# A change to a kernel

A Trainium2 kernel in Tile. Each change is traced through the code before it is run; then its result is given, and at the end why.

## The inputs

From the reference program:

~~~python
D_MODEL = 2048
BATCH = 1
SEQ = 256
DEPTH = 1
DEC_BATCH = 1
DEC_SEQ = 64
PAST_LEN = 512
CHUNK = 64
N_META = 16
META_PAD = (-N_META) % CHUNK
CONV_K = 4
EPS = 1e-6
SSD_D_INNER = D_MODEL
SSD_HEAD_DIM = 64
SSD_HEADS = SSD_D_INNER // SSD_HEAD_DIM
SSD_GROUPS = 4
SSD_HPG = SSD_HEADS // SSD_GROUPS
SSD_STATE = 128
SSD_CONV_CH = SSD_D_INNER + 2 * SSD_GROUPS * SSD_STATE
GDN_HEADS = 16
GDN_HEAD_DIM = D_MODEL // GDN_HEADS
GDN_WIDTH = GDN_HEADS * GDN_HEAD_DIM
GDN_CONV_CH = 3 * GDN_WIDTH
MIX_WIDTH = SSD_D_INNER + GDN_WIDTH
D_FF = 4 * D_MODEL
SPLITS = (SSD_D_INNER, SSD_CONV_CH, SSD_HEADS, GDN_CONV_CH, GDN_WIDTH, GDN_HEADS, GDN_HEADS, D_MODEL, D_MODEL)
IN_COLS = sum(SPLITS)
SPLIT_IDX = tuple(int(v) for v in np.cumsum(SPLITS)[:-1])
kernel_name = "hybrid_ssd_gdn_streaming_step"
_first_inputs = setup_inputs
_narrow_inputs = setup_inputs
~~~

The reference program's inputs, by name, type and shape:

~~~text
x_prompt: float32 [1, 256, 2048]
x_sample: float32 [1, 64, 2048]
state_ssd_conv: float32 [1, 1, 3, 3072]
state_ssd: float32 [1, 1, 32, 64, 128]
state_gdn_conv: float32 [1, 1, 3, 6144]
state_gdn: float32 [1, 1, 16, 128, 128]
meta_tokens: float32 [16, 2048]
norm_mix_w: float32 [1, 2048]
w_in: float32 [1, 2048, 17472]
ssd_conv_w: float32 [1, 4, 3072]
ssd_conv_b: float32 [1, 3072]
ssd_dt_bias: float32 [1, 32]
ssd_a_log: float32 [1, 32]
ssd_d: float32 [1, 32]
ssd_norm_w: float32 [1, 2048]
gdn_conv_w: float32 [1, 4, 6144]
gdn_dt_bias: float32 [1, 16]
gdn_a_log: float32 [1, 16]
gdn_norm_w: float32 [1, 128]
w_out: float32 [1, 4096, 2048]
norm_mlp_w: float32 [1, 2048]
w_up: float32 [1, 2048, 8192]
w_down: float32 [1, 8192, 2048]
norm_f_w: float32 [2048]
~~~

## The kernel

This version passes the check below. Parts that the changes do not touch are left out, as marked.

~~~python
from contextlib import ExitStack
import concourse.bass as bass
import concourse.tile as tile
from concourse import mybir
from concourse.masks import make_identity
from concourse._compat import with_exitstack
F32 = mybir.dt.float32
F32R = mybir.dt.float32r
AF = mybir.ActivationFunctionType
ALU = mybir.AluOpType
AX = mybir.AxisListType
P = 128
D = 2048
KD = D // P
NMETA = 16
NPR = 256
NSA = 64
NLATE = NMETA - 4
NT = NMETA + NPR + NSA
NO = NPR + NSA
DFF = 4 * D
EPS = 1e-6
NEG = -1e30
BS = 32
C_ZA, C_X, C_B, C_C, C_DT = 0, 2048, 4096, 4608, 5120
C_Q, C_K, C_V, C_ZB = 5152, 7200, 9248, 11296
C_BETA, C_A, C_GA, C_GB = 13344, 13360, 13376, 15424
CH_LO = (0, 80, 208)
CH_N = (80, 128, 128)
L_LO = (16, 80, 208)
L_N = (64, 128, 128)
X_N = (96, 128, 128)
O_LO = (0, 64, 192)
@with_exitstack
def tile_hybrid_step(ctx: ExitStack, tc: tile.TileContext, i: dict, o: dict):
    nc = tc.nc
    PSUM = bass.MemoryType.PSUM
    const = ctx.enter_context(tc.tile_pool(name="const", bufs=1))
    keep = ctx.enter_context(tc.tile_pool(name="keep", bufs=1))
    wpool = ctx.enter_context(tc.tile_pool(name="wpool", bufs=2))
    dpool = ctx.enter_context(tc.tile_pool(name="dpool", bufs=1, space=bass.MemoryType.DRAM))
    psb = ctx.enter_context(tc.tile_pool(name="psb", bufs=4, space=PSUM))
    pss = ctx.enter_context(tc.tile_pool(name="pss", bufs=4, space=PSUM))
    def scr(name):
        return pss.tile([P, 512], F32, tag="sc", name=name)
    def mm(out, lhsT, rhs, start=True, stop=True, **kw):
        nc.tensor.matmul(out, lhsT=lhsT, rhs=rhs, start=start, stop=stop, **kw)
    def act(out, in_, func=AF.Copy, **kw):
        nc.scalar.activation(out=out, in_=in_, func=func, **kw)
    def tt(eng, out, a, b, op):
        eng.tensor_tensor(out=out, in0=a, in1=b, op=op)
    def stt(out, a, s, b, op0, op1):
        nc.vector.scalar_tensor_tensor(out=out, in0=a, scalar=s, in1=b, op0=op0, op1=op1)
    V, G = nc.vector, nc.gpsimd
    MUL, ADD, SUB = ALU.mult, ALU.add, ALU.subtract
    ctx.enter_context(tc.manual_schedule(engines={mybir.EngineType.PE}))
    ident = const.tile([P, P], F32, name="ident")
    make_identity(nc, ident)
    ones = const.tile([P, P], F32, name="ones")
    G.memset(ones, 1.0)
    half_pow = const.tile([P, 4], F32, name="half_pow")
    G.memset(half_pow, 0.5)
    nhalf_pow = const.tile([P, 4], F32, name="nhalf_pow")
    G.memset(nhalf_pow, -0.5)
    def transp(out, in_):
        n = in_.shape[0]
        nc.tensor.transpose(out, in_, ident[:n, :n])
    tri = const.tile([P, P], F32, name="tri")
    trib = const.tile([P, P], F32, name="trib")
    def masks():
        G.affine_select(out=tri, in_=ones, pattern=[[1, P]], compare_op=ALU.is_ge, fill=0.0, base=0, channel_multiplier=-1)
        G.tensor_copy(trib, tri)
        G.memset(trib[:64, 64:], 0.0)
    def new_u(name):
        return (keep.tile([P, KD, NT], F32R, tag="uh", name=name + "h"),
                keep.tile([P, KD, NT], F32R, tag="ul", name=name + "l"))
    uh, ul = new_u("u")
    acc = keep.tile([P, KD, NO], F32, name="acc")
    par = const.tile([P, 73], F32, name="par")
    cwa = const.tile([P, 4, 24], F32, name="cwa")
    cwb = const.tile([P, 4, 48], F32, name="cwb")
    sta = const.tile([P, 3, 24], F32, name="sta")
    stb = const.tile([P, 3, 48], F32, name="stb")
    dvec = const.tile([P, 16], F32, name="dvec")
    cso = const.tile([P, 6, 72], F32, name="cso")
    acs = const.tile([P, 3, 48], F32, name="acs")
    wdec = const.tile([P, 3, 48], F32, name="wdec")
    wd = const.tile([P, 3, 32], F32, name="wd")
    dt = const.tile([P, 3, 32], F32, name="dt")
    beta = const.tile([P, 3, 16], F32, name="beta")
    neg_eg = const.tile([P, 3, 16], F32, name="neg_eg")
    etot = const.tile([P, 3, 48], F32, name="etot")
    NM, SN, NP_, CB_, GN = 0, 16, 32, 48, 72
    rowd = dpool.tile([2, 48, NT], F32, name="rowd")
    xTd = dpool.tile([KD, P, NO], F32, name="xTd")
    hAd = dpool.tile([KD, P, NO], F32, name="hAd")
    DG = P * P + P
    aD = [dpool.tile([3, 4, DG], F32, name=f"aD{n}") for n in range(2)]
    uD = [dpool.tile([3, 4, DG], F32, name=f"uD{n}") for n in range(2)]
    uTD = [dpool.tile([3, 4, P // BS, BS, BS], F32, name=f"uTD{n}") for n in range(2)]
    def whole(t, c, n=P):
        return t[c, :, :P * P].rearrange("h (s t) -> s h t", t=P)[:n, :, :n]
    def diag(t):
        r = t.rearrange("c h (b r) -> (c h b) r", r=BS * P + BS)
        return r[:, :BS * P].rearrange("q (s t) -> q s t", t=P)[:, :, :BS]
    win, wout, wup, wdn = i["w_in"][0], i["w_out"][0], i["w_up"][0], i["w_down"][0]
    NQ = 4
    stream, raws, split = [], {}, {}
    def plan(srcs, nk):
        for c in range(nk // 4):
            stream.append([(c0, w[c * 512:(c + 1) * 512, :]) for c0, w in srcs])
    def plan_proj(c0):
        plan([(0, win[:, c0:c0 + 256])], KD)
    def plan_out(r0):
        for b in range(8):
            plan([(0, wout[r0:r0 + 512, b * 256:(b + 1) * 256])], 4)
    def plan_ssd(g):
        for b in range(2):
            plan_proj(C_X + g * 512 + b * 256)
        plan([(0, win[:, C_B + g * P:C_B + (g + 1) * P]), (P, win[:, C_C + g * P:C_C + (g + 1) * P])], KD)
        for b in range(2):
            plan_proj(C_ZA + g * 512 + b * 256)
    def plan_gdn(g):
        for c0 in (C_K, C_Q, C_V, C_ZB):
            for b in range(2):
                plan_proj(c0 + g * 512 + b * 256)
    plan_ssd(0)
    plan_ssd(1)
# ... lines 129 to 146 left out
    for q in range(NQ):
        for b in range(8):
            plan([(0, wup[:, q * 2048 + b * 256:q * 2048 + (b + 1) * 256])], KD)
        for b in range(8):
            plan([(0, wdn[q * 2048:(q + 1) * 2048, b * 256:(b + 1) * 256])], 16)
    def wload(n):
        if n >= len(stream) or n in raws:
            return
        raw = wpool.tile([P, 4, 256], F32, tag="raw", name="raw", bufs=3)
        for c0, src in stream[n]:
            nc.sync.dma_start(raw[:, :, c0:c0 + src.shape[1]], src.rearrange("(k p) c -> p k c", p=P))
        raws[n] = raw
    def wsplit(n):
        if n >= len(stream) or n in split:
            return
        wload(n)
        hi = wpool.tile([P, 4, 256], F32R, tag="hi", name="hi", bufs=3)
        act(hi, raws[n])
        lo = wpool.tile([P, 4, 256], F32R, tag="lo", name="lo", bufs=3)
        tt(G if n == 3 else V, lo, raws[n], hi.bitcast(F32), SUB)
        split[n] = hi, lo
    used, hold = [0], [len(stream)]
    def block(nk, mov, n0s, n1):
        pt = [psb.tile([P, 512], F32, tag="big", name="pbig") for _ in range(2)]
        nch = nk // 4
        for c in range(nch):
            n = used[0]
            used[0] += 1
            wload(n + 3)
            for m in range(n, n + 3):
                if m < hold[0]:
                    wsplit(m)
            hi, lo = split[n]
            order = [(j, k) for k in range(4) for j in range(2)] if n < KD // 4 else [(j, k) for j in range(2) for k in range(4)]
            for j, k in order:
                n0, w = n0s[j], slice(j * P, (j + 1) * P)
                ps = pt[j][:, :n1 - n0]
                xh, xl = mov(c * 4 + k)
                first, last = c == 0 and k == 0, c == nch - 1 and k == 3
                mm(ps, hi[:, k, w], xh[:, n0:n1], first, False)
                rest = ((hi, xl), (lo, xh))[::-1 if n < KD // 4 else 1]
                for m, (a, x) in enumerate(rest):
                    mm(ps, a[:, k, w], x[:, n0:n1], False, last and m == 1)
                if not (last and j):
                    yield 3 * (n1 - n0 + 5) / 2400.0
        return pt
    def run(main, side=None):
        t = 0.0
        for w in main:
            t -= w
            while side is not None and t <= 0.0:
                d = next(side, None)
                if d is None:
                    side = None
                else:
                    t = max(t, -0.5) + d
        for _ in side or ():
            pass
    def umov(k):
        return uh[:, k, :], ul[:, k, :]
    def proj(n0=0, n1=None):
        return (yield from block(KD, umov, (n0, n0 if n1 is None else n1), NT))
    front = ctx.enter_context(ExitStack())
    start = ExitStack()
    fpool = front.enter_context(tc.tile_pool(name="fpool", bufs=1))
    NPRE, NC_, LAG = 2, 4, 8
    pre = [fpool.tile([P, 6 + NT], F32, name=f"pre{n}") for n in range(NPRE)]
# ... lines 214 to 216 left out
    cpool = front.enter_context(tc.tile_pool(name="cpool", bufs=1))
    sp0 = start.enter_context(tc.tile_pool(name="sp0", bufs=1))
    blk = sp0.tile([P, P], F32, name="blk")
    halfm = sp0.tile([P, 2, P], F32, name="halfm")
    tok = sp0.tile([P, 3, 64], F32, name="tok")
    zero = sp0.tile([P, 4 * DG // P], F32, name="zero")
# ... lines 223 to 229 left out
    for t in (tok, zero, acs):
        G.memset(t, 0.0)
    xctx = ExitStack()
    xp = xctx.enter_context(tc.tile_pool(name="xp", bufs=1))
    xs = []
    segs = [[(0, "meta", 0, 16), (16, "pr", 0, 96)], [(0, "pr", 96, 112)], [(0, "pr", 208, 48), (48, "sa", 0, 64)]]
    src = {"meta": i["meta_tokens"], "pr": i["x_prompt"][0], "sa": i["x_sample"][0]}
    def load_x(n):
        for p0, s, r0, nr in segs[n]:
            nc.sync.dma_start(xs[n][p0:p0 + nr, :], src[s][r0:r0 + nr, :])
    for n in range(3):
        xs.append(xp.tile([112, D], F32, name=f"x{n}"))
    load_x(0)
    load_x(1)
    prow = sp0.tile([73, P], F32, name="prow")
    for r0, name, nr in ((NM, "norm_mix_w", 16), (SN, "ssd_norm_w", 16), (NP_, "norm_mlp_w", 16), (CB_, "ssd_conv_b", 24), (GN, "gdn_norm_w", 1)):
        nc.sync.dma_start(prow[r0:r0 + nr, :], i[name][0].rearrange("(t c) -> t c", c=P))
    load_x(2)
    warm = sp0.tile([P, 1], F32, name="warm")
    act(warm, ones[:, 0:1], AF.Square)
    def load_cols(dst, row, n):
        ps = scr("pcol")
        transp(ps[:, :n], row[:n, :])
        V.tensor_copy(dst, ps[:, :n])
    xT = [cpool.tile([P, 4, NT], F32, tag=t, name="xT", bufs=b) for t, b in (("q", 2), ("k", 2), ("v", 1))]
    xT.append(sp0.tile([P, 4, NT], F32, name="xT3"))
    junk = acc.rearrange("p k n -> p (k n)")[:112, :]
    ssx = sp0.tile([112, 4], F32, name="ssx")
    rsx = sp0.tile([112, 3], F32, name="rsx")
    dgx = sp0.tile([112, 3, 112], F32, name="dgx")
    rbx = sp0.tile([P, NT], F32, name="rbx")
    HD = D // 2
    def sumsq(f, x, d0, n):
        d = junk[:, d0:d0 + x.shape[1]]
        if f is act:
            act(d, x, AF.Square, accum_out=ssx[:, n:n + 1])
        else:
            V.scalar_tensor_tensor(out=d, in0=x, scalar=1.0, in1=x, op0=MUL, op1=MUL, accum_out=ssx[:, n:n + 1])
    def flip(n, k):
        ps = scr("pu").rearrange("p (k t) -> p k t", k=4)[:, :, :112]
        for m in range(4):
            transp(ps[:, m, :], xs[n][:, (k + m) * P:(k + m + 1) * P])
        return xT[k // 4][:, :, n * 112:(n + 1) * 112], ps
    def root(n):
        r = rsx[:, n:n + 1]
        V.tensor_scalar(out=r, in0=ssx[:, n:n + 1], scalar1=1.0 / D, scalar2=EPS, op0=MUL, op1=ADD)
        tt(G, r, r, nhalf_pow[:112, 0:1], ALU.pow)
    def spread_d(n):
        V.tensor_scalar(out=dgx[:, n, :], in0=ident[:112, :112], scalar1=rsx[:, n:n + 1], scalar2=None, op0=MUL)
    manual = ExitStack()
    manual.enter_context(tc.manual_schedule())
    pw_ = scr("pwarm")
    for n in range(8):
        mm(pw_[:, :P], ident, ident)
    prx = psb.tile([P, 512], F32, tag="big", name="prx")
    sumsq(act, xs[0], 0, 0)
    for k in range(0, KD, 4):
        (V.tensor_copy if k < 8 else act)(*flip(0, k))
    root(0)
    sumsq(V, xs[1], D, 1)
    for k in range(0, KD, 4):
        act(*flip(1, k))
    root(1)
    load_cols(par, prow, 73)
    for n in range(3):
        wload(n)
    sumsq(act, xs[2][:, :HD], 0, 2)
    sumsq(V, xs[2][:, HD:], D, 3)
    tt(V, ssx[:, 2:3], ssx[:, 2:3], ssx[:, 3:4], ADD)
    root(2)
    spread_d(0)
    spread_d(1)
    act(*flip(2, 0))
    late = [flip(2, k) for k in (4, 8, 12)]
    spread_d(2)
    wsplit(0)
    for n in range(3):
        mm(prx[:, n * 112:(n + 1) * 112], ones[:112, :], dgx[:, n, :])
    act(rbx, prx[:, :NT])
    for a in late:
        act(*a)
    xctx.close()
    sp = start.enter_context(tc.tile_pool(name="sp", bufs=1))
    ut = {}
    def u_scale(k):
        ut[k] = sp0.tile([P, NT], F32, tag="ut", name="ut", bufs=6)
        tt(G if k % 2 else V, ut[k], xT[k // 4][:, k % 4, :], rbx, MUL)
    def u_split(k):
        t, w = ut.pop(k), par[:, NM + k:NM + k + 1]
        act(uh[:, k, :], t, AF.Copy, scale=w)
        stt(ul[:, k, :], t, w, uh[:, k, :].bitcast(F32), MUL, SUB)
    def ctile(tag, name, bufs):
        return cpool.tile([P, 4, NT], F32, tag=tag, name=name, bufs=bufs)
    def ftile(name):
        return fpool.tile([P, 340], F32, tag="c", name=name, bufs=NC_)[:, :NO]
    def conv(ps, ti, w, ct, bias, st, dst, n0=0):
        t = pre[npre[0] % NPRE]
        npre[0] += 1
        act(t[:, 3 + n0:275], ps[:, 0:272 - n0])
        act(t[:, 278:342], ps[:, 272 - n0:336 - n0])
        G.tensor_copy(t[:, 275:278], st)
        G.tensor_copy(cso[:, 0:3, ti], t[:, 272:275])
        G.tensor_copy(cso[:, 3:6, ti], t[:, 339:342])
        c = fpool.tile([P, 340], F32, tag="c", name="c", bufs=NC_)
        if bias is None:
            act(c[:, n0:339], t[:, n0:339], AF.Copy, scale=w[:, 0, ct:ct + 1])
        else:
            act(c[:, n0:339], t[:, n0:339], AF.Identity, scale=w[:, 0, ct:ct + 1], bias=bias)
        for k in range(1, 4):
            stt(c[:, n0:339], t[:, n0 + k:k + 339], w[:, k, ct:ct + 1], c[:, n0:339], MUL, ADD)
        m0 = NMETA if n0 else 0
        act(dst[:, m0:272], c[:, m0:272], AF.Silu)
        act(dst[:, 272:336], c[:, 275:339], AF.Silu)
    def conv_a(ps, ct, dst, n0=0):
        conv(ps, ct, cwa, ct, par[:, CB_ + ct:CB_ + ct + 1], sta[:, :, ct], dst, n0)
    def conv_b(ps, ct, dst, n0=0):
        conv(ps, 24 + ct, cwb, ct, None, stb[:, :, ct], dst, n0)
    def proj_ssd(g):
        x4 = ctile("q", "x4", 2)
        bc = ctile("k", "bc", 2)
        z4 = cpool.tile([P, 4, NO], F32, tag="z", name="z4", bufs=1)
        for b in range(2):
            pt = yield from proj()
            for j in range(2):
                conv_a(pt[j], g * 4 + b * 2 + j, x4[:, b * 2 + j, :])
        pt = yield from proj(0, NLATE)
        conv_a(pt[0], 16 + g, bc[:, 0, :])
        conv_a(pt[1], 20 + g, bc[:, 1, :], NLATE)
        for b in range(2):
            pt = yield from proj(NMETA)
            for j in range(2):
                act(z4[:, b * 2 + j, :], pt[j][:, :NO], AF.Silu)
        return x4, bc, z4
    def proj_gdn(g):
        ts = [ctile("q", "q4", 2), ctile("k", "k4", 2), ctile("v", "v4", 1)]
        z4 = cpool.tile([P, 4, NO], F32, tag="z", name="z4", bufs=1)
        for n in (1, 0, 2):
            for b in range(2):
                n0 = NLATE if n == 0 else 0
                pt = yield from proj(n0)
                for j in range(2):
                    conv_b(pt[j], n * 16 + g * 4 + b * 2 + j, ts[n][:, b * 2 + j, :], n0)
        for b in range(2):
            pt = yield from proj(NMETA)
            for j in range(2):
                act(z4[:, b * 2 + j, :], pt[j][:, :NO], AF.Silu)
        return (*ts, z4)
    main0, tiles0 = None, []
    def kept(gen, to):
        to.append((yield from gen))
    main0 = kept(proj_ssd(0), tiles0)
    hold[0] = 0
    for k in range(4):
        u_scale(k)
    for k in range(KD):
        u_split(k)
        if k + 4 < KD:
            u_scale(k + 4)
        if k % 4 == 1 and k < KD - 4:
            wsplit(k // 4 + 1)
        for _ in range(2 if k < KD - 1 else 1):
            next(main0)
    manual.close()
    hold[0] = len(stream)
    cra = sp.tile([96, P], F32, name="cra")
    nc.sync.dma_start(cra, i["ssd_conv_w"][0].rearrange("k (t c) -> (k t) c", c=P))
    crb = [sp.tile([96, P], F32, name=f"crb{n}") for n in range(2)]
    crb_src = i["gdn_conv_w"][0].rearrange("k (t c) -> (k t) c", c=P)
    for n in range(2):
        nc.sync.dma_start(crb[n], crb_src[n * 96:(n + 1) * 96, :])
    sra = sp.tile([72, P], F32, name="sra")
    nc.sync.dma_start(sra, i["state_ssd_conv"][0, 0].rearrange("k (t c) -> (k t) c", c=P))
    srb = [sp.tile([72, P], F32, name=f"srb{n}") for n in range(2)]
    srb_src = i["state_gdn_conv"][0, 0].rearrange("k (t c) -> (k t) c", c=P)
    for n in range(2):
        nc.sync.dma_start(srb[n], srb_src[n * 72:(n + 1) * 72, :])
    for h in range(2):
        nc.sync.dma_start(dvec[h * 64:(h + 1) * 64, :], i["ssd_d"][0].rearrange("(t h) -> h t", h=2)[h].partition_broadcast(64))
    pb = sp.tile([P, 2, 48], F32, name="pb")
# ... lines 409 to 412 left out
    load_cols(cwa.rearrange("p k t -> p (k t)"), cra, 96)
    load_cols(sta.rearrange("p k t -> p (k t)"), sra, 72)
    for n in range(2):
        load_cols(cwb.rearrange("p k t -> p (k t)")[:, n * 96:(n + 1) * 96], crb[n], 96)
        load_cols(stb.rearrange("p k t -> p (k t)")[:, n * 72:(n + 1) * 72], srb[n], 72)
    wt = sp.tile([P, KD, 64], F32, name="wt")
    nc.sync.dma_start(wt[:, :, 0:32], win[:, C_DT:C_DT + 32].rearrange("(k p) c -> p k c", p=P))
    nc.sync.dma_start(wt[:, :, 32:64], win[:, C_BETA:C_BETA + 32].rearrange("(k p) c -> p k c", p=P))
    ptok = psb.tile([P, 512], F32, tag="big", name="ptok")
    for n in range(2):
        w, wr = wt[:, n * 8:(n + 1) * 8, :], wpool.tile([P, 8, P], F32R, tag="hi", name="wtr", bufs=3)
        act(wr[:, :, 0:64], w)
        tt(V, wr[:, :, 64:], w, wr[:, :, 0:64].bitcast(F32), SUB)
        for k in range(8):
            mm(ptok[:, :NT], wr[:, k, :], uh[:, n * 8 + k, :], n == 0 and k == 0, False)
            mm(ptok[:, :NT], wr[:, k, :], ul[:, n * 8 + k, :], False, n == 1 and k == 7)
    tokT = sp.tile([P, NT], F32, name="tokT")
    act(tokT, ptok[:, :NT])
    def tokens():
        yield 1.0
        for c in range(3):
            lo, n = CH_LO[c], CH_N[c]
            ps = scr("ptk")
            transp(ps[:n, :P], tokT[:, lo:lo + n])
            V.tensor_copy(tok[:n, c, :], ps[:n, :64])
            tt(V, tok[:n, c, :], tok[:n, c, :], ps[:n, 64:P], ADD)
        nega = sp.tile([P, 48], F32, name="nega")
        act(nega, pb[:, 1, :], AF.Exp)
        V.tensor_scalar(out=nega, in0=nega, scalar1=-1.0, scalar2=None, op0=MUL)
        sx = sp.tile([P, 3, 48], F32, name="sx")
        for a, b, t0 in ((0, 32, 0), (32, 48, 48)):
            tt(V, sx[:, :, a:b], tok[:, :, t0:t0 + b - a], pb[:, 0:1, a:b].to_broadcast([P, 3, b - a]), ADD)
        e = sp.tile([P, 3, 48], F32, name="e")
        s_ = sp.tile([P, 3, 48], F32, name="s_")
        s2 = sp.tile([P, 3, 48], F32, name="s2")
        pl = sp.tile([P, 3, 48], F32, name="pl")
        stt(e, sx, -1.0, sx, MUL, ALU.max)
        act(e, e, AF.Exp, scale=-1.0)
        V.tensor_scalar(out=s_, in0=e, scalar1=2.0, scalar2=None, op0=ADD)
        V.reciprocal(s_, s_)
        tt(V, s_, s_, e, MUL)
        tt(V, s2, s_, s_, MUL)
        V.tensor_scalar(out=pl, in0=s2, scalar1=1.0 / 17, scalar2=None, op0=MUL)
        for d in (15, 13, 11, 9, 7, 5, 3):
            stt(pl, pl, 1.0 / d, s2, ADD, MUL)
        stt(pl, pl, 1.0, s_, ADD, MUL)
        V.tensor_scalar(out=pl, in0=pl, scalar1=2.0, scalar2=None, op0=MUL)
        stt(pl, sx, 0.0, pl, ALU.max, ADD)
        V.tensor_copy(dt, pl[:, :, 0:32])
        la = sp.tile([P, 3, 48], F32, name="la")
        tt(V, la, pl, nega.unsqueeze(1).to_broadcast([P, 3, 48]), MUL)
        act(beta, tok[:, :, 32:48], AF.Exp, scale=-1.0)
        V.tensor_scalar(out=beta, in0=beta, scalar1=1.0, scalar2=None, op0=ADD)
        V.reciprocal(beta, beta)
        yield 15.5
        pcum = scr("pcum")
        ptot = scr("ptot")
        pv = pcum[:, :144].rearrange("p (c h) -> p c h", h=48)
        tv = ptot[:, :288].rearrange("p (c h) -> p c h", h=48)
        mm(pv[:80, 0, :], tri[:80, :80], la[:80, 0, :])
        mm(pv[:, 1, :], tri, la[:, 1, :])
        mm(pv[:, 2, :], trib, la[:, 2, :])
        mm(tv[:, 0, :], ones[:80, :], la[:80, 0, :])
        mm(tv[:, 1, :], ones, la[:, 1, :])
        mm(tv[:, 2, :], blk, la[:, 2, :])
        mm(tv[:, 3, :], halfm[:, 0, :], la[:, 2, :])
        mm(tv[:, 4, :], halfm[:, 1, :], la[:, 2, :])
        V.tensor_copy(acs[:80, 0, :], pv[:80, 0, :])
        V.tensor_copy(acs[:, 1:3, :], pv[:, 1:3, :])
        tt(V, wdec, tv[:, 0:3, :], acs, SUB)
        act(wdec, wdec, AF.Exp)
        act(etot[:, 0, :], tv[:, 1, :], AF.Exp)
        act(etot[:, 1:3, :], tv[:, 3:5, :], AF.Exp)
        act(neg_eg, acs[:, :, 32:48], AF.Exp)
        V.tensor_scalar(out=neg_eg, in0=neg_eg, scalar1=-1.0, scalar2=None, op0=MUL)
        tt(V, wd, dt, wdec[:, :, 0:32], MUL)
        yield 2.5
        rows = sp.tile([48, 2, NT], F32, name="rows")
# ... lines 491 to 498 left out
    def new_y():
        return (cpool.tile([P, 4, NO], F32R, tag="yh", name="yh"), cpool.tile([P, 4, NO], F32R, tag="yl", name="yl"))
    def rstd_bcast(pool, ssum, n, width):
        pc = scr("prs")
        mm(pc[:n, 256:257], ssum[:, :n], ones[:, 0:1])
        r = pool.tile([P, 1], F32, tag="r1", name="r1", bufs=2)
        V.tensor_scalar(out=r[:n], in0=pc[:n, 256:257], scalar1=1.0 / width, scalar2=EPS, op0=MUL, op1=ADD)
        tt(G, r[:n], r[:n], nhalf_pow[:n, 0:1], ALU.pow)
        dg = pool.tile([P, P], F32, tag="dg", name="dg", bufs=2)
        V.tensor_scalar(out=dg[:n, :n], in0=ident[:n, :n], scalar1=r[:n, 0:1], scalar2=None, op0=MUL)
        yield 4.2
        pr = scr("prb")
        mm(pr[:, :n], ones[:n, :], dg[:n, :n])
        return pr[:, :n]
    def scan_ssd(g, sg, x4, bc, z4):
        gh = slice(g * 8, (g + 1) * 8)
        eab = sg.tile([P, 4, NT], F32, tag="eab", name="eab")
# ... lines 516 to 518 left out
        def load_decay(c):
            em = sg.tile([P, 8, P], F32, tag="E", name="em", bufs=2)
            nc.sync.dma_start(em[:CH_N[c], :, :L_N[c]], rowd[0, gh, L_LO[c]:L_LO[c] + L_N[c]].partition_broadcast(CH_N[c]))
            ems.append(em)
        hs = sg.tile([P, 512], F32, tag="h", name="hs", bufs=4)
        sti = sg.tile([P, 4, P], F32, tag="sio", name="sio", bufs=2)
# ... lines 525 to 527 left out
        ps = scr("psi")
# ... lines 529 to 532 left out
        def by_head(t, n, per_head):
            return t[:n].rearrange("s (h p) -> s h p", p=64), per_head.unsqueeze(2).to_broadcast([n, 8, 64])
        for c in range(3):
# ... lines 536 to 542 left out
            bt = [sg.tile([P, P], F32R, tag=f"bt{m}", name="bt", bufs=2) for m in range(2)]
# ... lines 544 to 548 left out
            xt = sg.tile([P, 512], F32, tag="xt", name="xt", bufs=1)
            xw = sg.tile([P, 512], F32, tag="xw", name="xw", bufs=1)
            psv, wdv = by_head(ps, n, wd[:n, c, gh])
            tt(V, xw[:n].rearrange("s (h p) -> s h p", p=64), psv, wdv, MUL)
            xwr = [sg.tile([P, 512], F32R, tag=f"xw{m}", name="xwr", bufs=1) for m in range(2)]
            act(xwr[0][:n], xw[:n])
            tt(V, xwr[1][:n], xw[:n], xwr[0][:n].bitcast(F32), SUB)
            yz = sg.tile([P, 4, P], F32, tag="yz", name="yz", bufs=2)
            tt(G, yz[:, :, :nl], x4[:, :, l0:l0 + nl], dvec[:, g * 4:(g + 1) * 4].unsqueeze(2).to_broadcast([P, 4, nl]), MUL)
            cb = sg.tile([P, P], F32, tag="cb", name="cb", bufs=2)
# ... lines 559 to 573 left out
            for ph, (e, h, r0, r1) in zip(phs, upd):
                hn = sg.tile([P, 512], F32, tag="h", name="hn", bufs=4)
# ... lines 576 to 599 left out
            if c:
                yo = sg.tile([P, 4, P], F32, tag="yo", name="yo", bufs=1)
# ... lines 602 to 608 left out
            sq = sg.tile([P, 4, P], F32, tag="sq", name="sq", bufs=1)
# ... lines 610 to 622 left out
            if c == 2:
                for h, dst in zip(new, (o["ssd_p"], o["ssd_s"])):
# ... lines 625 to 627 left out
                    st = sg.tile([P, 4, P], F32, tag="sio", name="sio", bufs=2)
# ... lines 629 to 631 left out
    def scan_gdn(g, sg, q4, k4, v4, z4):
# ... lines 633 to 635 left out
        def t2k(tag, name, bufs):
            return sg.tile([P, 4, P], F32, tag=tag, name=name, bufs=bufs)
# ... lines 638 to 640 left out
        def pview(name):
            return scr(name).rearrange("p (h c) -> p h c", h=4)
        def small(tag, bufs=2):
            return sg.tile([P, 4], F32, tag=tag, name=tag, bufs=bufs)
        def ssq(src, n, dst):
            q = t2k("sq", "sq", 2)
            for h in heads:
                act(q[:n, h, :], src[:, h, :], AF.Square, accum_out=dst[:n, h:h + 1])
        def b4(t, n, w=P):
            return t[:n].unsqueeze(2).to_broadcast([n, 4, w])
        em, a, kw, kk, cf, qq = [], [], [], [], [], []
        eq = []
        for h in heads:
            e_ = fpool.tile([P, 340], F32, tag="c", name="eq", bufs=NC_)
# ... lines 655 to 707 left out
        NB = 12 * (P // BS)
        nb, HB = NB // 3, BS // 2
        NE = 64 + NB
        ab = sg.tile([P, BS, BS], F32, tag="TZ", name="ab", bufs=1)
# ... lines 712 to 725 left out
        ub = sg.tile([P, BS, BS], F32, tag="XW", name="ub", bufs=1)
        def rows(s0):
            for e in range(2):
                act(ub[:NB, s0:s0 + HB, e * HB:(e + 1) * HB].rearrange("p s t -> p t s"), ubt[e * 64:e * 64 + NB, :, s0:s0 + HB])
# ... lines 730 to 739 left out
        u = sg.tile([P, 3, 4, P], F32, tag="U", name="u")
# ... lines 741 to 746 left out
        tr = sg.tile([P, 12, 64], F32, tag="TZ", name="tr", bufs=1)
# ... lines 748 to 755 left out
            def view(t):
                return t.rearrange("p (c h t) -> p c h t", h=4, t=r)
# ... lines 758 to 781 left out
        for c in range(3):
# ... lines 783 to 787 left out
            xw = sg.tile([P, 8, P], F32, tag="XW", name="xw", bufs=1)
# ... lines 789 to 825 left out
            def update(pS, e, s):
                for h in heads:
                    stt(s[:, h, :], s[:, h, :], etot[:, e, 32 + g * 4 + h:33 + g * 4 + h], pS[:, h, :], MUL, ADD)
# ... lines 829 to 852 left out
            tt(V, yl[:, :, o0:o0 + nl], ob[:, :, :nl], yh[:, :, o0:o0 + nl].bitcast(F32), SUB)
    def out_proj(r0, y, first, merge=None):
        yh, yl = y
        for b in range(8):
            pt = yield from block(4, lambda k: (yh[:, k, :], yl[:, k, :]), (0, 0), NO)
            for j in range(2):
                d, pj = acc[:, b * 2 + j, :], pt[j][:, :NO]
                if merge:
                    merge(b * 2 + j, pj)
                elif first:
                    act(d, pj)
                else:
                    tt(V, d, d, pj, ADD)
    def scratch():
        for k in range(KD):
            nc.sync.dma_start(xTd[k], xT[k // 4][:, k % 4, NMETA:])
            yield 1.0
        for n in range(2):
            for t in (aD, uD):
                for c in range(3):
                    nc.sync.dma_start(t[n][c].rearrange("h (p r) -> (h p) r", r=4 * DG // P), zero)
    def chain(*gens):
        for g in gens:
            yield from g
    def gate_a():
        done = []
        def store():
            nc.sync.dma_start(hAd[done[0][0]], done.pop(0)[1])
        for b in range(8):
            pt = yield from proj(NMETA)
            for j in range(2):
                k = b * 2 + j
                xr = ftile("xr")
                nc.sync.dma_start(xr, xTd[k])
                sgt = ftile("sgt")
                act(sgt, pt[j][:, :NO], AF.Sigmoid)
                tt(V, sgt, sgt, acc[:, k, :], MUL)
                tt(G, sgt, sgt, xr, ADD)
                done.append((k, sgt))
                if len(done) > 1:
                    store()
        store()
    sgb = []
    def gate_b():
        for b in range(8):
            if b % 2 == 0:
                sgb.append(cpool.tile([P, 4, NO], F32, tag="qksv"[b // 2], name="sgb", bufs=[2, 2, 1, 1][b // 2]))
            pt = yield from proj(NMETA)
            for j in range(2):
                k = b * 2 + j
                s, d = sgb[-1][:, k % 4, :], acc[:, k, :]
                act(s, pt[j][:, :NO], AF.Sigmoid)
                xr = ftile("xr")
                nc.sync.dma_start(xr, hAd[k])
                tt(V, d, d, s, MUL)
                tt(G, d, d, xr, ADD)
    run(main0, chain(tokens(), scratch()))
    start.close()
    ys, tiles = {}, [tiles0[0]]
    def out_a(g):
        yield from out_proj(g * 512, ys[g], g == 0)
    def out_b(g):
        yield from out_proj(2048 + g * 512, ys[4 + g], g == 0)
    with ExitStack() as sctx:
        sg = sctx.enter_context(tc.tile_pool(name="sg", bufs=1))
        run(kept(proj_ssd(1), tiles), scan_ssd(0, sg, *tiles[0]))
        run(chain(out_a(0), kept(proj_ssd(2), tiles)), scan_ssd(1, sg, *tiles[1]))
        run(chain(out_a(1), kept(proj_ssd(3), tiles)), scan_ssd(2, sg, *tiles[2]))
        run(chain(out_a(2), kept(proj_gdn(0), tiles)), scan_ssd(3, sg, *tiles[3]))
    with ExitStack() as sctx:
        sg = sctx.enter_context(tc.tile_pool(name="sgg", bufs=1))
        run(chain(out_a(3), gate_a(), kept(proj_gdn(1), tiles)), scan_gdn(0, sg, *tiles[4]))
        run(chain(out_b(0), kept(proj_gdn(2), tiles)), scan_gdn(1, sg, *tiles[5]))
        run(chain(out_b(1), kept(proj_gdn(3), tiles)), scan_gdn(2, sg, *tiles[6]))
        run(chain(out_b(2), gate_b()), scan_gdn(3, sg, *tiles[7]))
        hnh, hnl = new_u("hn")
        h2 = const.tile([P, NO], F32, name="h2")
        def normed(k):
            d, w = acc[:, k, :], par[:, NP_ + k:NP_ + k + 1]
            act(hnh[:, k, :NO], d, AF.Copy, scale=w)
            stt(hnl[:, k, :NO], d, w, hnh[:, k, :NO].bitcast(F32), MUL, SUB)
        def merge(k, pt):
            d, q = acc[:, k, :], ftile("q")
            tt(V, q, sgb[k // 4][:, k % 4, :], pt, MUL)
            tt(V, d, d, q, ADD)
            if k >= LAG:
                normed(k - LAG)
        run(out_proj(3584, ys[7], False, merge))
        for k in range(KD - LAG, KD):
            normed(k)
    front.close()
    mp = ctx.enter_context(tc.tile_pool(name="mp", bufs=1))
    rbc = mp.tile([P, NO], F32, name="rbc")
    def mlp_rstd():
        toks = ((0, 0), (128, 0), (192, 64))
        yield 5.0
        for k in range(KD):
            q = h2 if k == 0 else mp.tile([P, NO], F32, tag="hf", name="q", bufs=3)
            act(q, acc[:, k, :], AF.Square)
            if k:
                tt(V, h2, h2, q, ADD)
            yield 0.9
        pc = scr("prs")
        r = mp.tile([P, 4], F32, name="rm")
        G.memset(r, 1.0)
        for n, (t0, _) in enumerate(toks):
            mm(pc[:, n:n + 1], h2[:, t0:t0 + P], ones[:, 0:1])
        V.tensor_scalar(out=r[:, 0:3], in0=pc[:, 0:3], scalar1=1.0 / D, scalar2=EPS, op0=MUL, op1=ADD)
        tt(G, r, r, nhalf_pow, ALU.pow)
        pr = scr("prb")
        yield 3.5
        for n, (t0, d) in enumerate(toks):
            dg = mp.tile([P, P], F32, tag="dg", name="dg", bufs=3)
# ... lines 966 to 968 left out
    def conv_states():
        for r in range(6):
            yield 1.0
            ps = scr("pcs")
            transp(ps[:72, :P], cso[:, r, :])
            ct = mp.tile([72, P], F32, tag="ct", name="ct", bufs=2)
            act(ct, ps[:72, :P])
            a, b = (o["ssd_conv_p"], o["gdn_conv_p"]) if r < 3 else (o["ssd_conv_s"], o["gdn_conv_s"])
            nc.sync.dma_start(a[0, 0, r % 3].rearrange("(t c) -> t c", c=P), ct[:24, :])
            nc.sync.dma_start(b[0, 0, r % 3].rearrange("(t c) -> t c", c=P), ct[24:, :])
    hid = {}
    def hidden(q, b, pt):
        hh, hl = hid[q]
        for j in range(2):
            k = b * 2 + j
            t = mp.tile([P, NO], F32, tag="hf", name="hf", bufs=3)
            stt(t, pt[j][:, :NO], 0.0, rbc, ALU.max, MUL)
            act(t, t, AF.Square)
            act(hh[:, k, :], t)
            tt(V, hl[:, k, :], t, hh[:, k, :].bitcast(F32), SUB)
    def mlp_up():
        return (yield from block(KD, lambda k: (hnh[:, k, :], hnl[:, k, :]), (0, 0), NO))
    def mlp_down(q, b):
        hh, hl = hid[q]
        pt = yield from block(16, lambda k: (hh[:, k, :], hl[:, k, :]), (0, 0), NO)
        for j in range(2):
            d = acc[:, b * 2 + j, :]
            tt(V, d, d, pt[j][:, :NO], ADD)
    def mlp_first():
        return [(yield from mlp_up()), (yield from mlp_up())]
    toks = ((0, slice(0, P), 0), (P, slice(0, P), P), (192, slice(64, P), 256))
    fss = mp.tile([P, 3, 8], F32, name="fss")
    fsum = mp.tile([P, 3], F32, name="fsum")
    frs = mp.tile([P, 3], F32, name="frs")
    yts = []
    def final_tiles():
        for name in ("uh", "ul"):
            t = keep.tile([P, KD, NT], F32R, tag=name, name="yt").bitcast(F32).rearrange("p k n -> p (k n)")
            yts.extend((t[:, 0:D], t[:, D:2 * D]))
        nc.sync.dma_start(yts[3], i["norm_f_w"].partition_broadcast(P))
    def final_part(b, t):
        w, (t0, n, _) = slice(b * 256, (b + 1) * 256), toks[t]
        ps = scr("pf")
        for k in range(2):
            transp(ps[:, k * P:(k + 1) * P], acc[:, b * 2 + k, t0:t0 + P])
        fj = mp.tile([P, 256], F32, tag="fj", name="fj", bufs=2)
        act(fj[n], ps[n, :256], AF.Square, accum_out=fss[n, t, b:b + 1])
        tt(V, yts[t][n, w], ps[n, :256], yts[3][n, w], MUL)
    def final_cols(b):
        for t in range(3):
            yield 1.5
            final_part(b, t)
    def final_sum():
        for t, (_, n, _) in enumerate(toks):
            r = fsum[n, t:t + 1]
            V.tensor_reduce(out=r, in_=fss[n, t, 0:7], axis=AX.X, op=ADD)
            V.tensor_scalar(out=r, in0=r, scalar1=1.0 / D, scalar2=EPS, op0=MUL, op1=ADD)
        yield 1.0
    for q in range(NQ):
        hid[q] = (mp.tile([P, 16, NO], F32R, tag="hh", name="hh"), mp.tile([P, 16, NO], F32R, tag="hl", name="hl"))
# ... lines 1029 to 1041 left out
    H = D // 2
# ... lines 1043 to 1058 left out
_INS = ["x_prompt", "x_sample", "state_ssd_conv", "state_ssd", "state_gdn_conv", "state_gdn", "meta_tokens", "norm_mix_w",
        "w_in", "ssd_conv_w", "ssd_conv_b", "ssd_dt_bias", "ssd_a_log", "ssd_d", "ssd_norm_w", "gdn_conv_w", "gdn_dt_bias",
        "gdn_a_log", "gdn_norm_w", "w_out", "norm_mlp_w", "w_up", "w_down", "norm_f_w"]
_OUTS = [("y_prompt", (1, 256, 2048)), ("y_sample", (1, 64, 2048)),
         ("ssd_conv_p", (1, 1, 3, 3072)), ("ssd_p", (1, 1, 32, 64, 128)), ("gdn_conv_p", (1, 1, 3, 6144)), ("gdn_p", (1, 1, 16, 128, 128)),
         ("ssd_conv_s", (1, 1, 3, 3072)), ("ssd_s", (1, 1, 32, 64, 128)), ("gdn_conv_s", (1, 1, 3, 6144)), ("gdn_s", (1, 1, 16, 128, 128))]
def kernel(**inputs):
# ... lines 1066 to 1072 left out
    for name in _INS:
        a = _np.ascontiguousarray(inputs[name])
        arrays[f"in_{name}_dram"] = a
        ins[name] = nc.dram_tensor(f"in_{name}_dram", a.shape, _mybir.dt.from_np(a.dtype), kind="ExternalInput").ap()
    for name, shape in _OUTS:
        outs[name] = nc.dram_tensor(f"out_{name}_dram", shape, _mybir.dt.float32, kind="ExternalOutput").ap()
# ... lines 1079 to 1083 left out
~~~

## The check

Each version is built for the chip and then run in the instruction-level simulator with its race detector on. The run must end, and the outputs must be finite and agree with the reference within bounds. A version can fail by a data race, a semaphore race, a deadlock, NaN or inf, wrong values, a read of memory that it has not written, or a refusal by the build. The simulator fills memory that was never written with NaN and refuses most reads of bytes that still belong to an earlier tile. Tile gives a tile its slot at its first write; tiles of one tag take their slots in the order in which the code first writes them, while other ready work may be reordered; a deadlock over slots is found when the kernel is built.

## Change 1, to the kernel above

~~~diff
--- before.py
+++ after.py
@@ -161,10 +161,17 @@
             return
         wload(n)
         hi = wpool.tile([P, 4, 256], F32R, tag="hi", name="hi", bufs=3)
-        act(hi, raws[n])
         lo = wpool.tile([P, 4, 256], F32R, tag="lo", name="lo", bufs=3)
-        tt(G if n == 3 else V, lo, raws[n], hi.bitcast(F32), SUB)
+        if n < NRAW:
+            for k in range(4):
+                w = par[:, NM + n % 4 * 4 + k:NM + n % 4 * 4 + k + 1]
+                act(hi[:, k, :], raws[n][:, k, :], AF.Copy, scale=w)
+                stt(lo[:, k, :], raws[n][:, k, :], w, hi[:, k, :].bitcast(F32), MUL, SUB)
+        else:
+            act(hi, raws[n])
+            tt(V, lo, raws[n], hi.bitcast(F32), SUB)
         split[n] = hi, lo
+    NRAW = 2 * KD // 4
     used, hold = [0], [len(stream)]
     def block(nk, mov, n0s, n1):
         pt = [psb.tile([P, 512], F32, tag="big", name="pbig") for _ in range(2)]
@@ -231,102 +238,99 @@
         G.memset(t, 0.0)
     xctx = ExitStack()
     xp = xctx.enter_context(tc.tile_pool(name="xp", bufs=1))
-    xs = []
-    segs = [[(0, "meta", 0, 16), (16, "pr", 0, 96)], [(0, "pr", 96, 112)], [(0, "pr", 208, 48), (48, "sa", 0, 64)]]
+    X_LO, XS = (0, P, 2 * P), (P, P, NT - 2 * P)
+    segs = [[(0, "meta", 0, 16), (16, "pr", 0, 112)], [(0, "pr", 112, 128)], [(0, "pr", 240, 16), (16, "sa", 0, 64)]]
     src = {"meta": i["meta_tokens"], "pr": i["x_prompt"][0], "sa": i["x_sample"][0]}
-    def load_x(n):
+    xs = [xp.tile([P, D], F32, name=f"x{n}") for n in range(3)]
+    HD = D // 2
+    def load_x(n, c0=0, c1=D):
         for p0, s, r0, nr in segs[n]:
-            nc.sync.dma_start(xs[n][p0:p0 + nr, :], src[s][r0:r0 + nr, :])
-    for n in range(3):
-        xs.append(xp.tile([112, D], F32, name=f"x{n}"))
+            nc.sync.dma_start(xs[n][p0:p0 + nr, c0:c1], src[s][r0:r0 + nr, c0:c1])
+    manual = ExitStack()
+    manual.enter_context(tc.manual_schedule())
+    warm = sp0.tile([P, 1], F32, name="warm")
+    act(warm, ones[:, 0:1], AF.Square)
+    prow = sp0.tile([73, P], F32, name="prow")
+    for r0, name, nr in ((NM, "norm_mix_w", 16), (SN, "ssd_norm_w", 16), (NP_, "norm_mlp_w", 16), (CB_, "ssd_conv_b", 24), (GN, "gdn_norm_w", 1)):
+        nc.scalar.dma_start(prow[r0:r0 + nr, :], i[name][0].rearrange("(t c) -> t c", c=P))
+    turned = []
+    for dst, source, n in ((cwa, i["ssd_conv_w"][0], 96), (sta, i["state_ssd_conv"][0, 0], 72), (cwb, i["gdn_conv_w"][0], 96), (stb, i["state_gdn_conv"][0, 0], 72)):
+        flat = source.rearrange("k (t c) -> (k t) c", c=P)
+        cols = dst.rearrange("p k t -> p (k t)")
+        for r0 in range(0, flat.shape[0], n):
+            row = sp0.tile([96, P], F32, name=f"row{len(turned)}")
+            nc.scalar.dma_start(row[:n, :], flat[r0:r0 + n, :])
+            turned.append((cols[:, r0:r0 + n], row, n))
     load_x(0)
     load_x(1)
-    prow = sp0.tile([73, P], F32, name="prow")
-    for r0, name, nr in ((NM, "norm_mix_w", 16), (SN, "ssd_norm_w", 16), (NP_, "norm_mlp_w", 16), (CB_, "ssd_conv_b", 24), (GN, "gdn_norm_w", 1)):
-        nc.sync.dma_start(prow[r0:r0 + nr, :], i[name][0].rearrange("(t c) -> t c", c=P))
-    load_x(2)
-    warm = sp0.tile([P, 1], F32, name="warm")
-    act(warm, ones[:, 0:1], AF.Square)
+    wload(0)
+    load_x(2, 0, HD)
+    load_x(2, HD, D)
+    wload(1)
+    wload(2)
     def load_cols(dst, row, n):
         ps = scr("pcol")
         transp(ps[:, :n], row[:n, :])
         V.tensor_copy(dst, ps[:, :n])
+    def warmer(n):
+        ps = scr("pwarm")
+        for _ in range(n):
+            mm(ps[:, :P], ident, ident)
     xT = [cpool.tile([P, 4, NT], F32, tag=t, name="xT", bufs=b) for t, b in (("q", 2), ("k", 2), ("v", 1))]
     xT.append(sp0.tile([P, 4, NT], F32, name="xT3"))
-    junk = acc.rearrange("p k n -> p (k n)")[:112, :]
-    ssx = sp0.tile([112, 4], F32, name="ssx")
-    rsx = sp0.tile([112, 3], F32, name="rsx")
-    dgx = sp0.tile([112, 3, 112], F32, name="dgx")
+    flat = acc.rearrange("p k n -> p (k n)")
+    ssx = sp0.tile([P, 3], F32, name="ssx")
+    rsx = sp0.tile([P, 3], F32, name="rsx")
+    dgx = sp0.tile([P, 3, P], F32, name="dgx")
     rbx = sp0.tile([P, NT], F32, name="rbx")
-    HD = D // 2
-    def sumsq(f, x, d0, n):
-        d = junk[:, d0:d0 + x.shape[1]]
+    def flip(n, k):
+        x0, w = X_LO[n], XS[n]
+        ps = scr("pu").rearrange("p (k t) -> p k t", k=4)[:, :, :w]
+        for m in range(4):
+            transp(ps[:, m, :], xs[n][:w, (k + m) * P:(k + m + 1) * P])
+        h, l = uh[:, k:k + 4, x0:x0 + w], ul[:, k:k + 4, x0:x0 + w]
+        act(h, ps)
+        tt(V, l, ps, h.bitcast(F32), SUB)
+    def sumsq(f, n):
+        x, d, s = xs[n][:XS[n], :], flat[:XS[n], n % 2 * D:(n % 2 + 1) * D], ssx[:XS[n], n:n + 1]
         if f is act:
-            act(d, x, AF.Square, accum_out=ssx[:, n:n + 1])
+            act(d, x, AF.Square, accum_out=s)
         else:
-            V.scalar_tensor_tensor(out=d, in0=x, scalar=1.0, in1=x, op0=MUL, op1=MUL, accum_out=ssx[:, n:n + 1])
-    def flip(n, k):
-        ps = scr("pu").rearrange("p (k t) -> p k t", k=4)[:, :, :112]
-        for m in range(4):
-            transp(ps[:, m, :], xs[n][:, (k + m) * P:(k + m + 1) * P])
-        return xT[k // 4][:, :, n * 112:(n + 1) * 112], ps
+            V.scalar_tensor_tensor(out=d, in0=x, scalar=1.0, in1=x, op0=MUL, op1=MUL, accum_out=s)
     def root(n):
-        r = rsx[:, n:n + 1]
-        V.tensor_scalar(out=r, in0=ssx[:, n:n + 1], scalar1=1.0 / D, scalar2=EPS, op0=MUL, op1=ADD)
-        tt(G, r, r, nhalf_pow[:112, 0:1], ALU.pow)
-    def spread_d(n):
-        V.tensor_scalar(out=dgx[:, n, :], in0=ident[:112, :112], scalar1=rsx[:, n:n + 1], scalar2=None, op0=MUL)
-    manual = ExitStack()
-    manual.enter_context(tc.manual_schedule())
-    pw_ = scr("pwarm")
-    for n in range(8):
-        mm(pw_[:, :P], ident, ident)
-    prx = psb.tile([P, 512], F32, tag="big", name="prx")
-    sumsq(act, xs[0], 0, 0)
-    for k in range(0, KD, 4):
-        (V.tensor_copy if k < 8 else act)(*flip(0, k))
-    root(0)
-    sumsq(V, xs[1], D, 1)
-    for k in range(0, KD, 4):
-        act(*flip(1, k))
-    root(1)
-    load_cols(par, prow, 73)
-    for n in range(3):
-        wload(n)
-    sumsq(act, xs[2][:, :HD], 0, 2)
-    sumsq(V, xs[2][:, HD:], D, 3)
-    tt(V, ssx[:, 2:3], ssx[:, 2:3], ssx[:, 3:4], ADD)
-    root(2)
-    spread_d(0)
-    spread_d(1)
-    act(*flip(2, 0))
-    late = [flip(2, k) for k in (4, 8, 12)]
-    spread_d(2)
-    wsplit(0)
-    for n in range(3):
-        mm(prx[:, n * 112:(n + 1) * 112], ones[:112, :], dgx[:, n, :])
-    act(rbx, prx[:, :NT])
-    for a in late:
-        act(*a)
-    xctx.close()
-    sp = start.enter_context(tc.tile_pool(name="sp", bufs=1))
-    ut = {}
-    def u_scale(k):
-        ut[k] = sp0.tile([P, NT], F32, tag="ut", name="ut", bufs=6)
-        tt(G if k % 2 else V, ut[k], xT[k // 4][:, k % 4, :], rbx, MUL)
-    def u_split(k):
-        t, w = ut.pop(k), par[:, NM + k:NM + k + 1]
-        act(uh[:, k, :], t, AF.Copy, scale=w)
-        stt(ul[:, k, :], t, w, uh[:, k, :].bitcast(F32), MUL, SUB)
+        r = rsx[:XS[n], n:n + 1]
+        V.tensor_scalar(out=r, in0=ssx[:XS[n], n:n + 1], scalar1=1.0 / D, scalar2=EPS, op0=MUL, op1=ADD)
+        tt(G, r, r, nhalf_pow[:XS[n], 0:1], ALU.pow)
+        V.tensor_scalar(out=dgx[:XS[n], n, :XS[n]], in0=ident[:XS[n], :XS[n]], scalar1=r, scalar2=None, op0=MUL)
+    def spread():
+        prx = scr("prx")
+        for n in range(3):
+            mm(prx[:, X_LO[n]:X_LO[n] + XS[n]], ones[:XS[n], :], dgx[:XS[n], n, :XS[n]])
+        act(rbx, prx[:, :NT])
+    un = [flat[:, k * NT:(k + 1) * NT] for k in range(KD - 1)] + [sp0.tile([P, NT], F32, name="un")]
+    def whole_x(q):
+        tt(G, xT[q], uh[:, q * 4:q * 4 + 4, :].bitcast(F32), ul[:, q * 4:q * 4 + 4, :].bitcast(F32), ADD)
+    def renorm():
+        yield 4.9
+        for k in range(KD):
+            w = par[:, NM + k:NM + k + 1]
+            tt(V if k % 4 == 3 else G, un[k], xT[k // 4][:, k % 4, :], rbx, MUL)
+            act(uh[:, k, :], un[k], AF.Copy, scale=w)
+            stt(ul[:, k, :], un[k], w, uh[:, k, :].bitcast(F32), MUL, SUB)
+            yield 1.0
     def ctile(tag, name, bufs):
         return cpool.tile([P, 4, NT], F32, tag=tag, name=name, bufs=bufs)
     def ftile(name):
         return fpool.tile([P, 340], F32, tag="c", name=name, bufs=NC_)[:, :NO]
-    def conv(ps, ti, w, ct, bias, st, dst, n0=0):
+    def conv(ps, ti, w, ct, bias, st, dst, n0=0, rb=None):
         t = pre[npre[0] % NPRE]
         npre[0] += 1
-        act(t[:, 3 + n0:275], ps[:, 0:272 - n0])
-        act(t[:, 278:342], ps[:, 272 - n0:336 - n0])
+        if rb is None:
+            act(t[:, 3 + n0:275], ps[:, 0:272 - n0])
+            act(t[:, 278:342], ps[:, 272 - n0:336 - n0])
+        else:
+            tt(V, t[:, 3:275], ps[:, 0:272], rb[:, 0:272], MUL)
+            tt(V, t[:, 278:342], ps[:, 272:336], rb[:, 272:336], MUL)
         G.tensor_copy(t[:, 275:278], st)
         G.tensor_copy(cso[:, 0:3, ti], t[:, 272:275])
         G.tensor_copy(cso[:, 3:6, ti], t[:, 339:342])
@@ -340,8 +344,8 @@
         m0 = NMETA if n0 else 0
         act(dst[:, m0:272], c[:, m0:272], AF.Silu)
         act(dst[:, 272:336], c[:, 275:339], AF.Silu)
-    def conv_a(ps, ct, dst, n0=0):
-        conv(ps, ct, cwa, ct, par[:, CB_ + ct:CB_ + ct + 1], sta[:, :, ct], dst, n0)
+    def conv_a(ps, ct, dst, n0=0, rb=None):
+        conv(ps, ct, cwa, ct, par[:, CB_ + ct:CB_ + ct + 1], sta[:, :, ct], dst, n0, rb)
     def conv_b(ps, ct, dst, n0=0):
         conv(ps, 24 + ct, cwb, ct, None, stb[:, :, ct], dst, n0)
     def proj_ssd(g):
@@ -351,7 +355,7 @@
         for b in range(2):
             pt = yield from proj()
             for j in range(2):
-                conv_a(pt[j], g * 4 + b * 2 + j, x4[:, b * 2 + j, :])
+                conv_a(pt[j], g * 4 + b * 2 + j, x4[:, b * 2 + j, :], 0, None if g else rbx)
         pt = yield from proj(0, NLATE)
         conv_a(pt[0], 16 + g, bc[:, 0, :])
         conv_a(pt[1], 20 + g, bc[:, 1, :], NLATE)
@@ -379,30 +383,51 @@
         to.append((yield from gen))
     main0 = kept(proj_ssd(0), tiles0)
     hold[0] = 0
-    for k in range(4):
-        u_scale(k)
+    warmer(6)
+    load_cols(par, prow, 73)
+    for t in turned[:2]:
+        load_cols(*t)
+    for k in range(0, KD, 4):
+        flip(0, k)
+    for t in turned[2:]:
+        load_cols(*t)
+    warmer(3)
+    for k in range(0, KD, 4):
+        flip(1, k)
+    wsplit(0)
+    warmer(3)
+    flip(2, 0)
+    flip(2, 4)
     for k in range(KD):
-        u_split(k)
-        if k + 4 < KD:
-            u_scale(k + 4)
-        if k % 4 == 1 and k < KD - 4:
-            wsplit(k // 4 + 1)
         for _ in range(2 if k < KD - 1 else 1):
             next(main0)
+        if k == 0:
+            wsplit(1)
+        elif k == 1:
+            flip(2, 8)
+        elif k == 2:
+            flip(2, 12)
+            sumsq(act, 0)
+        elif k == 3:
+            sumsq(V, 1)
+            for q in range(4):
+                whole_x(q)
+            root(0)
+        elif k == 4:
+            wsplit(2)
+            sumsq(act, 2)
+        elif k == 7:
+            root(1)
+            wsplit(3)
+        elif k == 9:
+            root(2)
+        elif k == 12:
+            spread()
+            wsplit(4)
     manual.close()
     hold[0] = len(stream)
-    cra = sp.tile([96, P], F32, name="cra")
-    nc.sync.dma_start(cra, i["ssd_conv_w"][0].rearrange("k (t c) -> (k t) c", c=P))
-    crb = [sp.tile([96, P], F32, name=f"crb{n}") for n in range(2)]
-    crb_src = i["gdn_conv_w"][0].rearrange("k (t c) -> (k t) c", c=P)
-    for n in range(2):
-        nc.sync.dma_start(crb[n], crb_src[n * 96:(n + 1) * 96, :])
-    sra = sp.tile([72, P], F32, name="sra")
-    nc.sync.dma_start(sra, i["state_ssd_conv"][0, 0].rearrange("k (t c) -> (k t) c", c=P))
-    srb = [sp.tile([72, P], F32, name=f"srb{n}") for n in range(2)]
-    srb_src = i["state_gdn_conv"][0, 0].rearrange("k (t c) -> (k t) c", c=P)
-    for n in range(2):
-        nc.sync.dma_start(srb[n], srb_src[n * 72:(n + 1) * 72, :])
+    xctx.close()
+    sp = start.enter_context(tc.tile_pool(name="sp", bufs=1))
     for h in range(2):
         nc.sync.dma_start(dvec[h * 64:(h + 1) * 64, :], i["ssd_d"][0].rearrange("(t h) -> h t", h=2)[h].partition_broadcast(64))
     pb = sp.tile([P, 2, 48], F32, name="pb")
@@ -410,26 +435,22 @@
     nc.sync.dma_start(pb[:, 0, 32:48], i["gdn_dt_bias"][0].partition_broadcast(P))
     nc.sync.dma_start(pb[:, 1, 0:32], i["ssd_a_log"][0].partition_broadcast(P))
     nc.sync.dma_start(pb[:, 1, 32:48], i["gdn_a_log"][0].partition_broadcast(P))
-    load_cols(cwa.rearrange("p k t -> p (k t)"), cra, 96)
-    load_cols(sta.rearrange("p k t -> p (k t)"), sra, 72)
-    for n in range(2):
-        load_cols(cwb.rearrange("p k t -> p (k t)")[:, n * 96:(n + 1) * 96], crb[n], 96)
-        load_cols(stb.rearrange("p k t -> p (k t)")[:, n * 72:(n + 1) * 72], srb[n], 72)
     wt = sp.tile([P, KD, 64], F32, name="wt")
     nc.sync.dma_start(wt[:, :, 0:32], win[:, C_DT:C_DT + 32].rearrange("(k p) c -> p k c", p=P))
     nc.sync.dma_start(wt[:, :, 32:64], win[:, C_BETA:C_BETA + 32].rearrange("(k p) c -> p k c", p=P))
-    ptok = psb.tile([P, 512], F32, tag="big", name="ptok")
-    for n in range(2):
-        w, wr = wt[:, n * 8:(n + 1) * 8, :], wpool.tile([P, 8, P], F32R, tag="hi", name="wtr", bufs=3)
-        act(wr[:, :, 0:64], w)
-        tt(V, wr[:, :, 64:], w, wr[:, :, 0:64].bitcast(F32), SUB)
-        for k in range(8):
-            mm(ptok[:, :NT], wr[:, k, :], uh[:, n * 8 + k, :], n == 0 and k == 0, False)
-            mm(ptok[:, :NT], wr[:, k, :], ul[:, n * 8 + k, :], False, n == 1 and k == 7)
-    tokT = sp.tile([P, NT], F32, name="tokT")
-    act(tokT, ptok[:, :NT])
     def tokens():
-        yield 1.0
+        yield 8.0
+        ptok = scr("ptok")
+        for n in range(2):
+            w, wr = wt[:, n * 8:(n + 1) * 8, :], sp.tile([P, 8, P], F32R, tag="wtr", name="wtr", bufs=2)
+            act(wr[:, :, 0:64], w)
+            tt(V, wr[:, :, 64:], w, wr[:, :, 0:64].bitcast(F32), SUB)
+            for k in range(8):
+                mm(ptok[:, :NT], wr[:, k, :], uh[:, n * 8 + k, :], n == 0 and k == 0, False)
+                mm(ptok[:, :NT], wr[:, k, :], ul[:, n * 8 + k, :], False, n == 1 and k == 7)
+        tokT = sp.tile([P, NT], F32, name="tokT")
+        act(tokT, ptok[:, :NT])
+        yield 2.0
         for c in range(3):
             lo, n = CH_LO[c], CH_N[c]
             ps = scr("ptk")
@@ -906,7 +927,7 @@
                 nc.sync.dma_start(xr, hAd[k])
                 tt(V, d, d, s, MUL)
                 tt(G, d, d, xr, ADD)
-    run(main0, chain(tokens(), scratch()))
+    run(main0, chain(renorm(), tokens(), scratch()))
     start.close()
     ys, tiles = {}, [tiles0[0]]
     def out_a(g):
~~~

### Trace

1. Hunks, in order.
 - `wsplit`: for `n < NRAW` (2·16/4 = 8), `hi`/`lo` come from the raw weight times a `par` column.
 - x load: rows split 128/128/80 in `xs`; parameter and conv rows go through `nc.scalar.dma_start` into `sp0`; manual scheduling starts earlier.
 - `flip` writes raw x straight into `uh`/`ul`. `sumsq`, `root`, `spread`, `whole_x` and `renorm` are new or reshaped; `un` is cut from `acc`.
 - `conv`/`conv_a` gain `rb`, the 1/rms row, applied for g = 0.
 - Manual loop: flips, splits and statistics sit between the first 31 `next(main0)`.
 - `sp` opens later; `ptok` moves to `scr`, `wtr` to `sp`, both inside `tokens()`.
 - `run` puts `renorm()` before `tokens()`.

2. Which chunks see scaled weights? `plan_ssd(0)` first plans two `plan_proj(C_X...)`, each 4 chunks: stream entries 0..7. Entry n covers rows (n%4)·512 onward, so inner k needs norm column (n%4)·4+k, as written. Entry 8 (B/C) is unscaled and must meet normalized u. The split matches `NRAW` exactly. `NRAW` is bound before any `wsplit` call.

3. Rows of x. `segs[0]`: meta 0..15, prompt 0..111 at 16..127. `segs[1]`: prompt 112..239. `segs[2]`: prompt 240..255, then 64 samples, 80 rows. The sum is 336 = NT. `flip(2, k)` uses `xs[2][:80]`, columns 256..335, and four 128-column slots of one bank. No unwritten row is read.

4. Does a matmul read `uh` before its flip? Each reads all 336 columns of one k. Before the loop: flips (0,*), (1,*), (2,0), (2,4). `flip(2, 8)` follows k=1 and `flip(2, 12)` follows k=2. Each chunk has 8 groups, two per loop trip: chunk 1 starts at trip 4, chunk 2 at trip 8, chunk 3 at trip 12. Trip 4 needs k 4..7, written before the loop; trip 8 needs 8..11, written at trip 1; trip 12 needs 12..15, written at trip 2. All are ahead.

5. Weight slots, three each. `wsplit(0)` precedes the loop; 1 at trip 0, 2 at trip 4, 3 at trip 7, 4 at trip 12. Lookups `split[1]`, `split[2]`, `split[3]` come at trips 4, 8, 12: all present. `hi` for 3 reuses slot 0, last read by group 8 (trip 3); `hi` for 4 reuses slot 1, last read by group 16 (trip 7). Raw: `wload(3)` at trip 0 reuses raw 0, already split; `wload(4)` at trip 4 follows `wsplit(1)`; `wload(5)` at trip 8 follows `wsplit(2)`; `wload(6)` at trip 12 follows `wsplit(3)`. In `run`, n=4 asks `wload(7)` after `wsplit(4)`, and splits 5 and 6 reuse slots 2 and 3, whose matmuls are already issued. Every wait points backwards in code order, so the manual order closes no cycle.

6. `scr` slots, four. Each warmer, `load_cols`, `flip` and `spread` tile is read, if at all, right after it is written, by ACT or VectorE instructions placed before the next reuse. The unread warm tiles release after their matmuls. No tile is held across others, unlike the old `late` list.

7. Is `par` ready for `wsplit(0)`? `load_cols(par, prow, 73)` comes first, fed by the ACT-queue DMAs. `turned` gives 1+1+2+2 = 6 row tiles, all turned before any `conv`. The name `flat` is rebound to `acc` after that loop, but `turned` holds finished slices, and `sumsq` wants the `acc` meaning.

8. When does `renorm` overwrite raw x? This ordering is in traced code, so Tile guards accesses but would not repair a wrong sequence. A block yields 31 times; the 31 manual `next` calls leave only block 0's last group. Call yields inside `run` y=1,2,...: y=1 is block 1's first group, y=32 issues block 1's last group and block 2's first. Each costs 3·341/2400 = 0.42625. Side step k fires at the least y with 0.42625·y ≥ 4.9+k.
 - k=0: y=12; k=3: y=19. Chunk 0's readers end at y=8.
 - k=4: y=21; k=7: y=28. Chunk 1 ends at y=16.
 - k=8: y=31; k=11: y=38. Chunk 2 ends at y=24.
 - k=12: y=40; k=15: about y=47. Chunk 3's final group is issued at y=32.
 No raw reader comes after its overwrite.

9. And the other side: does block 2 find normalized values? Its chunk c starts at y=32+8c: k=0..3 from 32 (done 19), 4..7 from 40 (done 28), 8..11 from 48 (done 38), 12..15 from 56 (done about 47). The j=1 groups there cost 0.41125, a drift below one yield. The margin at k=12..15 is about nine yields. Both orders hold.

10. Scaling algebra: blocks 0 and 1 yield sum(w·par·x), and `conv` multiplies by `rb[:, 0:272]` and `rb[:, 272:336]`, matching the token columns, with n0=0. `rbx` is filled by `spread()` at trip 12; the first `conv_a` comes at y=1 of `run`. B, C and z get `rb=None` with normalized u. The VectorE product has one PSUM input and one SBUF input; the Trainium skill's PSUM page warns only against two PSUM tensor inputs.

11. `whole_x` runs at trip 3, after every flip and before `renorm`. It rebuilds x as hi+lo. GpSimd touches only SBUF there. `scratch()` stores this xT unnormalized, as the residual wants. `xT[0]`, `xT[1]` get written before `x4` and `bc`, so the two-slot tags hold.

12. `acc` as scratch: `sumsq` uses columns 0..2047 for n=0,2 (both ACT) and 2048..4095 for n=1. `un` takes 15·336 = 5040 of 5120, the sixteenth has its own tile. `out_a(0)` writes `acc` only in a later `run`. The overlaps are on one tile, so Tile orders them.

13. `spread`: three start=True matmuls write disjoint columns 0..127, 128..255, 256..335 of one bank. Clearing the written bits harms nothing, because none accumulates further. `dgx[:w, n, :w]` is written over exactly what is read.

14. `tokens`: `ptok` matmuls follow all 16 `renorm` steps in the chain, so they see normalized u with unscaled `wt`. The bank is its own `scr` tile, evacuated by `act(tokT, ...)`. Part of `tokens` is left out, on unchanged lines.

15. Space: `sp0` loses 8064 B of `ut`, and gains 1344 (`un`), 3072 (rows), 192 (`dgx`): smaller. `xp` stays at 24 KiB. Visible `sp` adds to 384+4096+8192+1344+192+3456+2688 = 20352 B, under the 24576 B of `xp` that set the old peak at the same stack level; a few of its lines are left out.

16. Weighing: no fault found. The riskiest access is `renorm` overwriting `uh`/`ul` between raw and normalized readers, closed by `yield 4.9` with `yield 1.0` against 0.42625 per group. Next is the slot order in the manual part, which steps 5 and 6 close. The forecast is that the version builds, runs and agrees.

Verdict before the run: it passes the check (chance of passing: 87 in 100).

### Result

The version passed the check. It also gave the right result on a Trainium2 chip.

## Why change 1 passed

A near version deadlocked:

~~~text
DeadlockException: Deadlock detected!
Tile wtr_927 (needed by I-928, InstActivation from kernel.py::49) is waiting for a slot of tag 'hi' of pool 'wpool' (bufs=3); all of that tag's slots are held by hi_815, hi_845, hi_901.
Tile raw_1075 (needed by I-1076, InstDMACopy from kernel.py::157) is waiting for a slot of tag 'raw' (without tag= or offset=, a tile's tag is its name) of pool 'wpool' (bufs=3); all of that tag's slots are held by raw_1045, raw_899, raw_970.
If the tiles on a line above must be live at the same time, raise bufs= for their tag or give some of them another tag.
  line 1100, in kernel: with _tile.TileContext(nc) as tc:
~~~

From that version to this one:

~~~diff
--- before.py
+++ after.py
@@ -443,5 +443,5 @@
         ptok = scr("ptok")
         for n in range(2):
-            w, wr = wt[:, n * 8:(n + 1) * 8, :], wpool.tile([P, 8, P], F32R, tag="hi", name="wtr", bufs=3)
+            w, wr = wt[:, n * 8:(n + 1) * 8, :], sp.tile([P, 8, P], F32R, tag="wtr", name="wtr", bufs=2)
             act(wr[:, :, 0:64], w)
             tt(V, wr[:, :, 64:], w, wr[:, :, 0:64].bitcast(F32), SUB)
~~~

The change could most easily have broken at the slots of `wtr`. `ptok` now runs inside `tokens()`, between groups of `block`. There `for m in range(n, n + 3)` has already split chunks n, n+1 and n+2, so three `hi` tiles fill `bufs=3`. Matmuls reading them still come later, and PE is under `tc.manual_schedule`.

The near version took `wtr` from `wpool` under `tag="hi"`. The message says so: `wtr_927` waits for `hi`, held by `hi_815`, `hi_845` and `hi_901`. Those tiles free only after matmuls placed behind the `ptok` matmuls, which need `wtr`: a cycle. The blocked `raw_1075` is likely a consequence, since raw tiles free only once later splits run.

This version writes `sp.tile(..., tag="wtr", name="wtr", bufs=2)`. The two loop trips get two slots outside the stream, so nothing waits on a later chunk.

The original kernel also used `tag="hi"`, but before `run(main0, ...)`. Only chunks 0 to 3 were split, and only chunk 3's last group was pending. The slots of chunks 1 and 2 could free from matmuls already issued.

The rule comes from the code and the message: a tile must not need a slot whose release stands behind its own reader in a fixed order.

The trace in hindsight. The deciding risk was not traced. Step 14 checks the order and bank of `ptok` but never asks where `wtr` gets its slots. Step 16 says of the slot order "which steps 5 and 6 close"; these leave out `wtr`, whose line in `tokens` closes it.

Step 5 is false in "reuse slots 2 and 3": with `bufs=3` and its own numbering from 0, splits 5 and 6 take slots 2 and 0. Its conclusion survives.

The yield counts of steps 8 and 9 and the 20352 B of step 15 recount correctly. The result settles the doubt over `renorm` overwriting `uh`/`ul`, and the left-out lines of `tokens` that steps 14 and 15 note; the chip run was right as well.

To carry over. When work moves into a side generator that runs between the groups of a prefetching weight stream, count the stream's live tiles of each tag there, and check that no borrowed slot depends on a matmul placed later in the manual PE order.
